# A change to a kernel

A Trainium2 kernel in Tile. Each change is traced through the code before it is run; then its result is given, and at the end why.

## The inputs

From the reference program:

~~~python
D_MODEL = 1024
BATCH = 1
SEQ = 256
DEPTH = 2
GRID_W = 64
CTX_LEN = 256
N_EVEN = (DEPTH + 1) // 2
N_ODD = DEPTH // 2
HEAD_DIM = 64
ATTN_HEADS = (D_MODEL // 2) // HEAD_DIM
ATTN_KV_HEADS = ATTN_HEADS // 4
ATTN_GROUP = ATTN_HEADS // ATTN_KV_HEADS
WINDOW = 128
ATTN_BLOCK = 128
ROPE_BASE = 10000.0
HGRN_EXPAND = 128
HGRN_WIDTH = D_MODEL // 2
HGRN_HEADS = HGRN_WIDTH // HGRN_EXPAND
HGRN_DK = HGRN_EXPAND
HGRN_DV = HGRN_EXPAND
CHUNK = 64
RET_HEADS = 4
RET_DK = D_MODEL // RET_HEADS
RET_DV = 2 * RET_DK
RET_BASE = 10000.0
FFN_HIDDEN = -(-8 * D_MODEL // (3 * 256)) * 256
A_Q = ATTN_HEADS * HEAD_DIM
A_KV = ATTN_KV_HEADS * HEAD_DIM
EVEN_PARTS = (('a_q', A_Q), ('a_k', A_KV), ('a_v', A_KV), ('b_q', HGRN_WIDTH), ('b_ff', HGRN_WIDTH),
              ('b_fb', HGRN_WIDTH), ('b_i', HGRN_WIDTH), ('b_g', HGRN_WIDTH))
EVEN_IN = A_Q + 2 * A_KV + 5 * HGRN_WIDTH
EVEN_OUT = A_Q + HGRN_HEADS * HGRN_DV
ODD_OUT = RET_HEADS * RET_DV
EPS = 1e-6
DN_HEADS = 8
def setup_inputs(seed=0):
    out = dict(first_inputs(seed))
    for name, value in second_inputs(seed + 1).items():
        if name != "x":
            out[name + "_2"] = value
    return out
def setup_inputs(seed=0):
    import zlib
    import numpy as np
    out = dict(_drawn_inputs(seed))
    spreads = {}
    factors = {'norm_g': 4.031,
     'attn_qk_norm_g': 8.0,
     'attn_sink': 8.0,
     'hgrn_out_norm_g': 8.0,
     'hgrn_lb': 8.0,
     'norm_mix_2': 4.818,
     'dn_norm_2': 7.643,
     'swa_q_norm_2': 8.0,
     'swa_k_norm_2': 8.0,
     'swa_sinks_2': 3.885,
     'norm_ffn_2': 3.041,
     'ffn_conv_b_2': 5.245}
    for name, (base, spread) in spreads.items():
        noise = np.random.default_rng([zlib.crc32(name.encode()), seed]).standard_normal(out[name].shape)
        drawn = base * np.exp(spread * noise) if base else spread * noise
        out[name] = jnp.asarray(drawn.astype(out[name].dtype))
    for name, factor in factors.items():
        out[name] = (out[name] * factor).astype(out[name].dtype)
    return out
~~~

## The kernel

This version passes the check below. Parts that the changes do not touch are left out, as marked.

~~~python
from contextlib import ExitStack, contextmanager
import numpy as np
import concourse.bass as bass
import concourse.tile as tile
from concourse import mybir
from concourse.ap import AP
from concourse._compat import with_exitstack
F32 = mybir.dt.float32
F32R = mybir.dt.float32r
I32 = mybir.dt.int32
AF = mybir.ActivationFunctionType
ALU = mybir.AluOpType
AX = mybir.AxisListType
PSUM = bass.MemoryType.PSUM
P = 128
D = 1024
NEG = -1.0e30
EPS = 1e-6
FFH = 2816
NFB = FFH // P
def _consts():
    c = {}
# ... lines 23 to 38 left out
    c["rmask"] = f(np.tile((np.arange(512) % 64 != 0)[None], (P, 1)))
# ... lines 40 to 43 left out
    for tb in range(2):
# ... lines 45 to 48 left out
    c["pinv"] = np.tile(pinv[None], (P, 1))
    groups = {"even": [k for k in c if k in ("rmask",) or k[:4] in ("acos", "asin")],
              "lev": [k for k in c if k.startswith("lev")]}
    groups["main"] = [k for k in c if not any(k in g for g in groups.values())]
    cols, arrs = {}, {}
    for g, names in groups.items():
        off = 0
        for k in names:
            cols[k] = (off, off + c[k].shape[1])
            off += c[k].shape[1]
        arrs[g] = np.ascontiguousarray(np.concatenate([c[k] for k in names], 1).astype(np.float32))
# ... lines 60 to 77 left out
_COLS, _ARRS = _consts()
def _rev(ap):
    dims = [list(d) for d in ap.ap]
    s, n = dims[-1]
    dims[-1] = [-s, n]
    return AP(ap.tensor, ap.offset + s * (n - 1), dims)
class Net:
    def __init__(self, ctx, tc, I, out):
        self.ctx, self.tc, self.nc, self.I, self.out = ctx, tc, tc.nc, I, out
        self.n = 0
        e = ctx.enter_context
        self.cp = e(tc.tile_pool(name="cp", bufs=1, reuse_waits="tile"))
        self.wp = e(tc.tile_pool(name="wp", bufs=2))
        self.st = e(tc.tile_pool(name="st", bufs=4))
        self.mpool = e(tc.tile_pool(name="mp", bufs=1, reuse_waits="tile"))
        self.gran, self.pool_every = 0, 4
    def t(self, pool, shape, dtype=F32, tag=None, bufs=None):
        self.n += 1
        kw = {} if bufs is None else {"bufs": bufs}
        return pool.tile(list(shape), dtype, tag=tag or f"u{self.n}", name=f"{tag or 'u'}_{self.n}", **kw)
    @contextmanager
    def psum(self, **banks):
        assert sum(banks.values()) == 8
        self.n += 1
        self.banks = banks
        with self.tc.tile_pool(name=f"ps{self.n}", bufs=1, space=PSUM, reuse_waits="tile") as self.ps:
            for tag in ("acc", "mod", "rc", "sm"):
                if tag in banks:
                    self.bank(tag)
            yield
    def bank(self, tag):
        if tag not in self.banks:
            tag = "acc" if tag == "mod" else "sm"
        return self.t(self.ps, [P, 512], tag=tag, bufs=self.banks[tag])
    def acc(self):
        return self.bank("acc")
    def sm(self):
        return self.bank("sm")
    def rc(self):
        return self.bank("rc")
    def sw(self):
        return self.bank("mod")
    def col(self, w=1, tag="col"):
        return self.t(self.st, [P, w], tag=f"{tag}{w}", bufs=8 if w == 1 else 3)
    def const(self, pool, group):
        a = _ARRS[group]
        ct = self.t(pool, a.shape, I32 if a.dtype == np.int32 else F32, tag=f"k_{group}", bufs=1)
        self.nc.sync.dma_start(ct, self.I[f"k_{group}"])
        return ct
    def c(self, name, group=None):
        a, b = _COLS[name]
        return (self.cmain if group is None else group)[:, a:b]
    def rsqrt(self, ss, w, scale):
        v = self.col(w, "rv")
        self.nc.gpsimd.tensor_scalar(v, ss, scale, EPS, ALU.mult, ALU.add)
        r = self.col(w, "rr")
        self.nc.gpsimd.tensor_tensor(r, v, self.neghalf[:, 0:w], ALU.pow)
        return r
    def split(self, hi, lo, src, lo_eng=None):
        self.nc.scalar.copy(hi, src)
        (lo_eng or self.nc.vector).tensor_tensor(lo, src, hi.bitcast(F32), ALU.subtract)
# ... lines 139 to 141 left out
        raw = v(self.t(self.wp, [P, 1024], tag="raw", bufs=4))
# ... lines 143 to 151 left out
    def mm3(self, out, ah, al, bh, bl, start, stop):
        mm = self.nc.tensor.matmul
        mm(out, lhsT=ah, rhs=bh, start=start, stop=False)
        mm(out, lhsT=ah, rhs=bl, start=False, stop=False)
        mm(out, lhsT=al, rhs=bh, start=False, stop=stop)
    def proj_tm(self, h, tbs, w, c0, cw, evac, rows=None, kbs=None, tail=0):
        kbs = list(range(w.shape[0] // P)) if kbs is None else list(kbs)
        per = min(len(kbs), 1024 // cw)
        outer = tail * per >= len(kbs)
        accs = {} if outer else {tb: self.acc() for tb in tbs}
        k0s = list(range(0, len(kbs), per))
        def load(k0):
            ks = kbs[k0:k0 + per]
            if rows is not None:
                srcs = rows(ks, c0, cw)
            else:
                s = w[ks[0] * P:(ks[-1] + 1) * P, c0:c0 + cw].rearrange("(k p) n -> p k n", p=P)
                srcs = [(0, P, 0, len(ks), s)]
            wh, wl = self.wload(srcs, len(ks), cw)
            return [(k, wh[:, j, :], wl[:, j, :]) for j, k in enumerate(ks)]
        def mul(tb, n, k, wh, wl):
            hh, hl = h(k)
            s = slice(n * P, n * P + P)
            self.mm3(accs[tb][:, :cw], hh[:, s], hl[:, s], wh, wl, k == kbs[0], k == kbs[-1])
        cut = len(k0s) - tail
        for k0 in k0s[:cut]:
            for kw in load(k0):
                for n, tb in enumerate(tbs):
                    mul(tb, n, *kw)
        last = [kw for k0 in k0s[cut:] for kw in load(k0)]
        for n, tb in enumerate(tbs):
            if outer:
                accs[tb] = self.acc()
            for kw in last:
                mul(tb, n, *kw)
            evac(tb, accs[tb][:, :cw])
    def proj_narrow(self, h, tbs, w, c0, cw, evac):
        for o in range(0, cw, 256):
            self.proj_tm(h, tbs, w, c0 + o, 256, lambda tb, pa, s=slice(o, o + 256): evac(tb, s, pa), tail=2)
    def wfm(self, w, c0):
        g = []
        for k0 in (0, 4):
            s = w[k0 * P:(k0 + 4) * P, c0:c0 + 256].rearrange("(k p) n -> p k n", p=P)
            g.append(self.wload([(0, P, 0, 4, s)], 4, 256))
        return lambda k: (g[k // 4][0][:, k % 4], g[k // 4][1][:, k % 4])
    def fm_block(self, h, t0, t1, wt, fb, out):
        s = slice(fb * P, fb * P + P)
        mm = self.nc.tensor.matmul
        for k in range(8):
            wh, wl = wt(k)
            hh, hl = h(k)
            mm(out, lhsT=wh[:, s], rhs=hh[:, t0:t1], start=k == 0, stop=False)
            mm(out, lhsT=wh[:, s], rhs=hl[:, t0:t1], start=False, stop=False)
            mm(out, lhsT=wl[:, s], rhs=hh[:, t0:t1], start=False, stop=k == 7)
    def fm_pair(self, h, T, w, c0):
        wt = self.wfm(w, c0)
        for f0 in range(0, 2, 512 // T):
            pa = self.acc().rearrange("p (f t) -> p f t", t=T)
            for f in range(512 // T):
                self.fm_block(h, 0, T, wt, f0 + f, pa[:, f])
            yield slice(f0, f0 + 512 // T), pa
    def setup(self):
        nc, I = self.nc, self.I
        self.cmain = self.const(self.cp, "main")
        self.ident = self.c("ident")
        self.neghalf = self.t(self.cp, [P, 40], tag="neghalf")
        nc.gpsimd.memset(self.neghalf, -0.5)
        self.half = self.t(self.cp, [P, 16], tag="half")
        nc.gpsimd.memset(self.half, 0.5)
        self.ones2 = self.t(self.cp, [P, 2], tag="ones2")
        nc.gpsimd.memset(self.ones2, 1.0)
        rows = self.t(self.wp, [P, 1024], tag="raw", bufs=4)[:96, :P]
        r8 = lambda a: a.rearrange("(k p) -> k p", p=P)
        self.vidx = {}
        at = 0
        def put(key, ap):
            nonlocal at
            n = ap.shape[0]
            nc.sync.dma_start(rows[at:at + n], ap)
            self.vidx[key] = at
            at += n
        put("c", I["c"].rearrange("o (k p) -> (o k) p", p=P))
        put("cc", r8(I["c_ctx"]))
        put("c2", I["c_2"].rearrange("o (k p) -> (o k) p", p=P))
        put("ng", I["norm_g"].rearrange("l s (k p) -> (l s k) p", p=P))
        put("nm", I["norm_mix_2"].rearrange("l (k p) -> (l k) p", p=P))
        put("nf", I["norm_ffn_2"].rearrange("l (k p) -> (l k) p", p=P))
        put("lb", I["hgrn_lb"].rearrange("l (k p) -> (l k) p", p=P))
        pt = self.sm()
        nc.tensor.transpose(pt[:, :at], rows[:at], self.ident[:at, :at])
        self.vc = self.t(self.cp, [P, 96], tag="vcols")
        nc.vector.tensor_copy(self.vc[:, :at], pt[:, :at])
        self.ones = self.t(self.cp, [P, 32], tag="ones")
        nc.gpsimd.memset(self.ones, 1.0)
        sil = self.sil = self.t(self.cp, [P, 24], tag="sil")
        nc.scalar.activation(sil, self.vc[:, 0:24], AF.Silu)
        self.cond = []
        for keys in ((0, 8), (16,)):
            s = self.t(self.cp, [P, 8, 32], tag=f"cond{len(self.cond)}")
            nc.gpsimd.memset(s, 0.0)
            for m, o in enumerate(keys):
                nc.vector.tensor_copy(s[:, :, m], sil[:, o:o + 8])
            self.cond.append(s)
    def vcol(self, key, i, n=8):
        a = self.vidx[key] + i * n
        return self.vc[:, a:a + n]
    def mods(self, w, bias, cond, nm):
        self.n += 1
        cols = self.t(self.mpool, [P, 2, 48], tag="modcols", bufs=4)
        dram = self.tc.dram_tile([nm, 6 * D], F32, name=f"moddram{self.n}")
        return {"w": w, "bias": bias, "cond": cond, "nm": nm, "cols": cols, "dram": dram}
    def mod_round(self, M, r, big=False):
        nc = self.nc
        w, cond = M["w"], M["cond"]
        pa = self.bank("mod")
        gw = 2 if big else 1
        for k in range(8):
            for g in range(0, 4, gw):
                raw = self.t(self.wp, [P, 1024], tag="raw", bufs=4) if big else self.t(self.mpool, [P, 512], tag="mraw", bufs=3)
                c0 = r * 2048 + g * 512
                nc.sync.dma_start(raw, w[k * P:k * P + P, c0:c0 + gw * 512])
                for q in range(gw):
                    nc.tensor.matmul(pa[32 * (g + q):32 * (g + q) + 32], lhsT=cond[:, k, :], rhs=raw[:, q * 512:q * 512 + 512],
                                     start=k == 0, stop=k == 7)
        self.mod_cols(M, r, pa, range(M["nm"]))
    def mod_sums(self, M, r, pool, v):
        nc = self.nc
        pa = self.bank("mod")
        for g in range(4):
            acc = self.t(pool, [P, 512], tag="macc", bufs=2)
            for k in range(8):
                raw = self.t(self.mpool, [P, 512], tag="mraw", bufs=3)
                c0 = r * 2048 + g * 512
                nc.sync.dma_start(raw, M["w"][k * P:k * P + P, c0:c0 + 512])
                if k:
                    nc.vector.scalar_tensor_tensor(acc, raw, v[:, k:k + 1], acc, ALU.mult, ALU.add)
                else:
                    nc.scalar.activation(acc, raw, AF.Copy, scale=v[:, 0:1])
            nc.tensor.matmul(pa[32 * g:32 * g + 32], lhsT=self.ones, rhs=acc, start=True, stop=True)
        self.mod_cols(M, r, pa, range(1))
    def mod_cols(self, M, r, pa, ms):
        nc = self.nc
        bias, cols, dram = M["bias"], M["cols"], M["dram"]
        row = self.t(self.mpool, [P, 512], tag="modrow", bufs=1)
        nc.gpsimd.memset(row, 0.0)
        for m in ms:
            src = bias[r * 2048:r * 2048 + 2048].rearrange("(g n) -> g n", n=512)
            nc.sync.dma_start(self.quads(row, m), src)
        nc.vector.tensor_tensor(row, pa, row, ALU.add)
        if r > 0:
            for m in ms:
                nc.sync.dma_start(dram[m, r * 2048:r * 2048 + 2048].rearrange("(g n) -> g n", n=512), self.quads(row, m))
        pt = self.bank("mod")
        for j in range(4):
            nc.tensor.transpose(pt[:, j * P:j * P + P], row[:, j * P:j * P + P], self.ident)
        v = pt.rearrange("p (j g q) -> p g j q", j=4, q=32)
        for m in ms:
            nc.vector.tensor_copy(cols[:, m, r * 16:r * 16 + 16].rearrange("p (g j) -> p g j", g=4), v[:, :, :, m])
    def quads(self, row, m):
        return row.rearrange("(g q) n -> g q n", q=32)[:, m]
    def modpair(self, cols, m, shift, scale, gain):
        a = self.t(self.mpool, [P, 8], tag="moda", bufs=4)
        self.nc.vector.scalar_tensor_tensor(a, cols[:, m, scale * 8:scale * 8 + 8], 1.0, gain, ALU.add, ALU.mult)
        return a, cols[:, m, shift * 8:shift * 8 + 8]
    def gate(self, pool, dram, m, sec, bufs=1):
        gt = self.t(pool, [P, D], tag="gate", bufs=bufs)
        self.nc.sync.dma_start(gt, dram[m, sec * D:sec * D + D].unsqueeze(0).to_broadcast([P, D]))
        return gt
    def square(self, x, pool, bufs=2):
        junk = self.t(pool, [P, x.shape[-1]], tag="xs", bufs=bufs)
        ss = self.col()
        self.nc.scalar.activation(junk, x, AF.Square, scale=float(D ** -0.5), accum_out=ss)
        return ss
    def norm_fm_rows(self, x, pool, bank="sm", part=EPS):
        nc = self.nc
        if isinstance(x, tuple):
            src, x = x[0], self.t(pool, [P, D], tag="xin", bufs=4)
            nc.sync.dma_start(x, src)
        ss = self.square(x if part is EPS else x[:, 512:], pool)
        rs = self.col(1, "rs")
        nc.gpsimd.tensor_scalar(ss, ss, part, None, ALU.add)
        nc.gpsimd.tensor_tensor(rs, ss, self.neghalf[:, 0:1], ALU.pow)
        diag = self.t(pool, [P, P], tag="diag", bufs=2)
        nc.vector.tensor_scalar(diag, self.ident, rs, None, ALU.mult)
        pts = []
        for half in range(2):
            pt = self.bank(bank)
            for j in range(4):
                k = half * 4 + j
                nc.tensor.matmul(pt[:, j * P:j * P + P], lhsT=x[:, k * P:k * P + P], rhs=diag, start=True, stop=True)
            pts.append(pt)
        return pts
    def norm_fm_cols(self, pts, ab, h, t0, pool):
        nc = self.nc
        a, b = ab
        hh, hl = h
        for half, pt in enumerate(pts):
            hf = self.t(pool, [P, 4, P], tag="hf", bufs=2)
            for j in range(4):
                k = half * 4 + j
                if j % 2:
                    nc.scalar.activation(hf[:, j], pt[:, j * P:j * P + P], AF.Identity, bias=b[:, k:k + 1], scale=a[:, k:k + 1])
                else:
                    nc.vector.tensor_scalar(hf[:, j], pt[:, j * P:j * P + P], a[:, k:k + 1], b[:, k:k + 1], ALU.mult, ALU.add)
# ... lines 356 to 359 left out
        def make(c0, last=False):
            def evac(tb, pa):
                w = pa.shape[-1]
                tmp = self.t(pool, [P, 512], tag="res", bufs=2)[:, :w]
                g = gt[tb // 2 * 2]
                nc.vector.tensor_tensor(tmp, pa, g[:, c0:c0 + w], ALU.mult)
                xc = x[tb][:, c0:c0 + w]
                (nc.vector if last and c0 else nc.gpsimd).tensor_tensor(xc, xc, tmp, ALU.add)
                if last:
                    (self.norm if c0 else self.norm_half)(tb)
            return evac
        return make
    def out_proj(self, h, tbs, w, x, gt, pool, rows=None, kbs=None):
        ev = self.residual(x, gt, pool)
        for c0 in (0, 512):
            self.proj_tm(h, tbs, w, c0, 512, ev(c0, True), rows=rows, kbs=kbs, tail=c0 // 128)
    def fm_tiles(self):
        hi, lo = self.hT
        return (hi, lo), lambda k: (hi[:, k], lo[:, k])
    def open_h(self, pool, T):
        self.T = T
        self.hT = tuple(self.t(pool, [P, 8, T], F32R, tag=nm) for nm in ("hTh", "hTl"))
    def scratch(self, x, ab):
        self.n += 1
        self.nx, self.nab, self.nss = x, ab(), {}
        self.ns = ExitStack()
        self.npool = self.ns.enter_context(self.tc.tile_pool(name=f"nm{self.n}", bufs=1, side="right", reuse_waits="tile"))
    def ffn(self, h, tbs, w_in, w_out, x, gt, follow, conv=None):
        nc, tc = self.nc, self.tc
        T = len(tbs) * P
        if follow:
            self.scratch(*follow)
        with tc.tile_pool(name=f"ff{self.n}", bufs=1, reuse_waits="tile") as pool:
            nb = 6 if T == 512 else 11
            gt = gt(pool)
            groups = [range(0, 6), range(6, 11)] if T == 512 else [range(0, 11)]
            for js in groups:
                hid = {}
                for j in js:
                    hi = self.t(pool, [P, 2, T], F32R, tag="hidh", bufs=nb)
                    lo = self.t(pool, [P, 2, T], F32R, tag="hidl", bufs=nb)
                    hid[j] = (hi, lo)
                    act = self.t(pool, [P, 2, T], tag="act", bufs=2)
                    c = (w_in, j * 256, FFH + j * 256)
                    for part, f, t, pa in self.first_pair(h, tbs, *c, pool, conv) if j == 0 else self.pairs(h, T, *c):
                        a = act[:, f, t]
                        if part == 1:
                            nc.vector.tensor_tensor(a, pa, a, ALU.mult)
                            self.split(hi[:, f, t], lo[:, f, t], a)
                        elif conv is None:
                            nc.scalar.activation(a, pa, AF.Silu)
                        else:
                            cv, cb = conv
                            for n, blk in enumerate(range(2 * j, 2 * j + 2)):
                                nc.vector.tensor_scalar(a[:, n], pa[:, n], cv[:, 2, blk:blk + 1], cb[:, blk:blk + 1], ALU.mult, ALU.add)
                                for s, tap in ((1, 1), (2, 0)):
                                    nc.vector.scalar_tensor_tensor(a[:, n, s:], pa[:, n, :T - s], cv[:, tap, blk:blk + 1], a[:, n, s:], ALU.mult, ALU.add)
                            nc.scalar.activation(a, a, AF.Silu)
                ev = self.residual(x, gt, pool)
                kbs = [2 * j + fb for j in js for fb in range(2)]
                for c0 in (0, 512):
                    end = js[-1] == 10
                    self.proj_tm(lambda k: (hid[k // 2][0][:, k % 2], hid[k // 2][1][:, k % 2]), tbs, w_out, c0, 512,
                                 ev(c0, end and follow is not None), kbs=kbs, tail=4 if end and c0 else 0)
    def pairs(self, h, T, w, *cols):
        for i, c0 in enumerate(cols):
            for fb, pa in self.fm_pair(h, T, w, c0):
                yield i, fb, slice(0, T), pa
    def first_pair(self, h, tbs, w, c0, c1, pool, together):
        nc = self.nc
        T = len(tbs) * P
        banks = [self.rc().rearrange("p (f t) -> p f t", t=T) for _ in range(2)] if together else None
        got = []
        def rows(ks, _, cw):
            return [(0, P, 0, len(ks), w[ks[0] * P:(ks[-1] + 1) * P, c:c + 256].rearrange("(k p) n -> p k n", p=P), slice(i * 256, i * 256 + 256))
                    for i, c in enumerate((c0, c1))]
        def evac(tb, pa):
            raw = self.t(pool, [P, 512], tag="res", bufs=2)
            nc.scalar.copy(raw, pa)
            t = slice(tb * P, tb * P + P)
            pt = None if together else self.sm().rearrange("p (i f t) -> p i f t", i=2, f=2)
            for i in range(2):
                for f in range(2):
                    nc.tensor.transpose(banks[i][:, f, t] if together else pt[:, i, f], raw[:, (2 * i + f) * P:(2 * i + f) * P + P], self.ident)
            got.append((t, pt))
        self.proj_tm(h, tbs, w, 0, 512, evac, rows=rows, tail=4)
        for t, pt in [(slice(0, T), banks)] if together else got:
            for i in range(2):
                yield i, slice(0, 2), t, pt[i] if together else pt[:, i]
    def bcast_rows(self, pool, ap, w, tag):
        r = self.t(pool, [P, w], tag=tag, bufs=1)
        self.nc.sync.dma_start(r, ap.unsqueeze(0).to_broadcast([P, w]))
        return r
    def softmax_rows(self, S, p, nmx, rs, scale, negsink):
        nc = self.nc
        nc.vector.tensor_reduce(nmx, S, AX.X, ALU.max, negate=True)
        nc.vector.tensor_scalar(nmx, nmx, scale, negsink, ALU.mult, ALU.min)
        nc.scalar.activation(p, S, AF.Exp, bias=nmx, scale=scale, accum_out=rs)
    def even(self, h, M, load, follow):
        nc, tc, I = self.nc, self.tc, self.I
        w = I["even_w_in"][0]
        TBS = [0, 1, 2, 3]
        AQ, AK, BQ, BFF, BFB, BI, BG = 0, 512, 768, 1280, 1792, 2304, 2816
        pool = lambda nm, **kw: tc.tile_pool(name=nm, bufs=1, reuse_waits="tile", **kw)
# ... lines 464 to 482 left out
            def gates_in(pair):
                for nm, c0 in (("ff", BFF), ("fb", BFB), ("q", BQ)):
                    st = src[nm, pair] = half(nm)
                    wt = self.wfm(w, c0 + pair * 256)
                    for fb in range(2):
                        pa = self.acc()
                        self.fm_block(h, 0, 512, wt, fb, pa)
                        nc.scalar.activation(st[fb], pa, AF.Copy, scale=0.5 if nm == "q" else 1.0)
# ... lines 491 to 497 left out
                    def ev_kv(tb, c, pa):
                        nc.scalar.copy(raw[tb][:, 512:], pa[:, :P])
                        nc.scalar.copy(av[:, tb], pa[:, P:])
# ... lines 501 to 532 left out
                def ev_g(tb, c, pa):
                    g = gs[tb][:, c]
                    nc.scalar.activation(g, pa, AF.Tanh, scale=0.5)
                    nc.vector.scalar_tensor_tensor(g, g, 1.0, pa, ALU.add, ALU.mult)
                    g2 = g.rearrange("p (h d) -> p h d", d=P)
                    nc.gpsimd.tensor_tensor(g2, g2, gain.unsqueeze(1).to_broadcast([P, 2, P]), ALU.mult)
# ... lines 539 to 551 left out
    def even_out(self, y, M, x, follow):
        nc, tc, I = self.nc, self.tc, self.I
        wo = I["even_w_out"][0]
        def rows(ks, c0, cw):
            r = []
            for i, k in enumerate(ks):
                if k < 4:
                    r.append((0, 64, i, i + 1, wo[k * 64:k * 64 + 64, c0:c0 + cw].unsqueeze(1)))
                    r.append((64, P, i, i + 1, wo[256 + k * 64:256 + k * 64 + 64, c0:c0 + cw].unsqueeze(1)))
                else:
                    r.append((0, P, i, i + 1, wo[k * P:k * P + P, c0:c0 + cw].unsqueeze(1)))
            return r
        self.scratch(x, follow)
        with tc.tile_pool(name="evo", bufs=1, reuse_waits="tile") as rp:
            gates = {2 * m: self.gate(rp, M["dram"], m, 2, 2) for m in range(2)}
            self.out_proj(y, [0, 1, 2, 3], wo, x, gates, rp, rows=rows)
    def hgrn_head(self, hp, ke, imask, hd, raw, lo2, hi2, v):
# ... lines 569 to 573 left out
        T = lambda: self.t(hp, [P, 512], tag="T", bufs=3)
        A = [self.t(hp, [P, 512], tag=f"A{d}{hd % 2}") for d in range(2)]
# ... lines 576 to 587 left out
        for d, kk in enumerate(sig):
            C = T() if d else C0
# ... lines 590 to 599 left out
            E = T()
# ... lines 601 to 615 left out
        for d in range(2):
            S = self.rc()
# ... lines 618 to 646 left out
        for n0 in (0, 4):
            U = [self.rc() for _ in range(2)]
# ... lines 649 to 667 left out
        for tb in range(4):
# ... lines 669 to 682 left out
        rs = self.rsqrt(ss, 4, 1.0 / P)
        nc.vector.tensor_tensor(tb3(sig[1]), tb3(o), rs.unsqueeze(2).to_broadcast([P, 4, P]), ALU.mult)
        yield
    def even_prep(self, ap, ke, raw, qT, kT):
        nc, I = self.nc, self.I
        gain = self.t(ap, [P, 10, 64], tag="qkg")
# ... lines 689 to 691 left out
        for tb in (2, 3, 0, 1):
# ... lines 693 to 730 left out
    def even_attention(self, ap, qT, kT, av, tbs):
        nc, tc, I = self.nc, self.tc, self.I
# ... lines 733 to 737 left out
        def scores(tb, g0, kv):
# ... lines 739 to 742 left out
            for g in range(2):
                S = self.sm()[:, :nk]
# ... lines 745 to 774 left out
        before = None
        for u in [(tb, g0, kv) for tb in tbs for g0 in (0, 2) for kv in range(2)]:
# ... lines 777 to 779 left out
            before = now
            yield
        output(*before)
    def load_x(self, pool, src, tag):
        r = []
        for tb in range(2):
            xt = self.t(pool, [P, D], tag=f"{tag}{tb}")
            self.nc.sync.dma_start(xt, src[tb * P:tb * P + P])
            r.append(xt)
        return r
    def norm_half(self, tb):
        if tb < len(self.nx):
            ss = self.square(self.nx[tb][:, :512], self.npool)
            self.nc.gpsimd.tensor_scalar(ss, ss, EPS, None, ALU.add)
            self.nss[tb] = ss
    def norm(self, tb):
        if tb < len(self.nx):
            pts = self.norm_fm_rows(self.nx[tb], self.npool, part=self.nss[tb])
            self.norm_fm_cols(pts, self.nab[tb // 2], self.hT, tb * P, self.npool)
    def normed(self):
        self.ns.close()
        return self.fm_tiles()[1]
    def layer_even(self, M, load):
        I = self.I
        TBS = [0, 1, 2, 3]
        cols = M["cols"]
        src = [I[nm][0, tb * P:tb * P + P] for nm in ("x", "ctx") for tb in range(2)]
        self.scratch([(a,) for a in src], lambda: None)
        pts = [self.norm_fm_rows(a, self.npool, banks) for a, banks in zip(self.nx, ("acc", "rc", "sm", "sm"))]
        self.mod_round(M, 0, big=True)
        ab = [self.modpair(cols, m, 0, 1, self.vcol("ng", 0)) for m in range(2)]
        for tb in TBS:
            self.norm_fm_cols(pts[tb], ab[tb // 2], self.hT, tb * P, self.npool)
        return lambda: self.even(self.normed(), M, load, lambda: [self.modpair(cols, m, 3, 4, self.vcol("ng", 1)) for m in range(2)])
    def even_ffn(self, x, M, M1, M2, M3, mp):
        I = self.I
        TBS = [0, 1, 2, 3]
        h = self.normed()
        self.mod_round(M1, 0)
        with self.tc.high_priority(-3000):
            for m, rs in ((M1, (1, 2)), (M2, (0, 1, 2)), (M3, (0, 1, 2))):
                for r in rs:
                    self.mod_sums(m, r, mp, self.sil[:, 0:8] if m is M1 else self.sil[:, 16:24])
        self.ffn(h, TBS, I["ffn_w_in"][0], I["ffn_w_out"][0], x, lambda p: {tb: self.gate(p, M["dram"], tb // 2, 5, 2) for tb in (0, 2)},
                 (x, lambda: [self.modpair(M1["cols"], m, 0, 1, self.vcol("ng", 2)) for m in range(2)]))
    def odd(self, h, x, M):
        nc, tc, I = self.nc, self.tc, self.I
        w, wo = I["odd_w_in"][0], I["odd_w_out"][0]
        TBS = [0, 1, 2, 3]
        with tc.tile_pool(name="od", bufs=1, reuse_waits="tile") as op:
            rope = self.const(op, "rope")
            co, si = rope[:, 0:256], rope[:, 256:512]
            for hp2 in range(2):
                yh = self.t(op, [P, 8, 256], F32R, tag="oyh", bufs=1)
                yl = self.t(op, [P, 8, 256], F32R, tag="oyl", bufs=1)
                for hd in (2 * hp2, 2 * hp2 + 1):
                    dec = self.t(op, [P, 4, 256], tag="dec", bufs=2)
                    nc.sync.dma_start(dec, I["k_dec"][:, hd * 1024:hd * 1024 + 1024].rearrange("p (s t) -> p s t", s=4))
                    v = self.t(op, [P, 4, 512], tag="ov", bufs=2)
                    self.proj_tm(h, TBS, w, 2048 + hd * 512, 512, lambda tb, pa: nc.scalar.copy(v[:, tb], pa), tail=0 if hd else 4)
                    fm = {}
                    for nm, c0, T in (("q", 0, 256), ("k", 1024, 512)):
                        wt = self.wfm(w, c0 + hd * 256)
                        tl = self.t(op, [P, 2, T], tag=f"o{nm}", bufs=2)
                        pas = []
                        for fb in range(2):
                            pa = self.acc()
                            self.fm_block(h, 0, T, wt, fb, pa[:, :T])
                            pas.append(pa)
                        if T == 512:
                            for fb in range(2):
# ... lines 851 to 866 left out
                    for s2 in range(2):
                        S = self.sm()
# ... lines 869 to 875 left out
                    for tb in range(2):
# ... lines 877 to 881 left out
                        nc.scalar.activation(y, o, AF.Square, accum_out=ss)
                        rs = self.rsqrt(ss, 1, 1.0 / 512)
                        nc.vector.scalar_tensor_tensor(y, o, rs, gs[:, tb], ALU.mult, ALU.mult)
                        py = self.sm()
                        for j in range(4):
# ... lines 887 to 889 left out
                if hp2 == 0:
                    gate = self.gate(op, M["dram"], 0, 2)
                else:
                    self.scratch(x[:2], lambda: [self.modpair(M["cols"], 0, 3, 4, self.vcol("ng", 3))])
                ev = self.residual(x, {0: gate}, op)
                for c0 in (0, 512):
                    self.proj_tm(lambda k, a=yh, b=yl: (a[:, k], b[:, k]), [0, 1], wo[hp2 * 1024:hp2 * 1024 + 1024], c0, 512, ev(c0, hp2 > 0),
                                 tail=hp2 * c0 // 128)
    def layer_odd(self, x, M, M1, done, room):
        I = self.I
        h = self.normed()
        done()
        self.odd(h, x, M)
        h = self.normed()
        self.setup2(room("c2"))
        self.open_h(room("h2"), 256)
        self.ffn(h, [0, 1], I["ffn_w_in"][1], I["ffn_w_out"][1], x, lambda p: {0: self.gate(p, M["dram"], 0, 5)},
                 (x[:2], lambda: [self.modpair(M1["cols"], 0, 0, 1, self.vcol("nm", 0))]))
    def setup2(self, cp):
        nc, I = self.nc, self.I
# ... lines 910 to 915 left out
        for i, nm in enumerate(("m_gt", "m_le")):
            nc.vector.tensor_copy(self.swmask[:, i * P:i * P + P], self.c(nm))
        with self.tc.tile_pool(name="s2", bufs=1, reuse_waits="tile") as sp:
# ... lines 919 to 961 left out
    def mixer2(self, h, x, M, l):
        nc, tc, I = self.nc, self.tc, self.I
        w = I["w_in_2"][l]
        TBS = [0, 1]
        Z, AB, SQ, SK, GA, GB = 3072, 4096, 4112, 5136, 5392, 6416
        pool = lambda name, **kw: tc.tile_pool(name=name, bufs=1, reuse_waits="tile", **kw)
        def gates(dst, c0):
            for hf in range(2):
                s = slice(hf * 512, hf * 512 + 512)
                self.proj_tm(h, TBS, w, c0 + hf * 512, 512, lambda tb, pa, s=s: nc.scalar.activation(dst[tb][:, s], pa, AF.Tanh, scale=0.5))
# ... lines 972 to 976 left out
                def ev_k(tb, pa):
                    nc.scalar.copy(sraw[tb][:, 1024:], pa[:, :256])
                    nc.vector.tensor_copy(dn.abr[:, tb], pa[:, 256:])
                def kab(ks, c0, cw):
                    r = lambda a, n: w[ks[0] * P:(ks[-1] + 1) * P, a:a + n].rearrange("(k p) n -> p k n", p=P)
                    return [(0, P, 0, len(ks), r(SK, 256), slice(0, 256)), (0, P, 0, len(ks), r(AB, 16), slice(256, 272))]
# ... lines 983 to 1017 left out
                def ev_z(tb, pa, hf=hf):
                    g = gz[tb][:, hf * 512:hf * 512 + 512].rearrange("p (h d) -> p h d", d=P)
                    pz = pa.rearrange("p (h d) -> p h d", d=P)
                    nc.scalar.activation(g, pz, AF.Tanh, scale=0.5)
                    nc.vector.scalar_tensor_tensor(g, g, 1.0, pz, ALU.add, ALU.mult)
                    nc.gpsimd.tensor_tensor(g, g, gain.unsqueeze(1).to_broadcast([P, 4, P]), ALU.mult)
# ... lines 1024 to 1039 left out
                        def ev_b(tb, pa, hf=hf):
                            c = yb[tb][:, hf * 512:hf * 512 + 512]
                            nc.vector.scalar_tensor_tensor(c, c, 1.0, pa, ALU.add, ALU.mult)
# ... lines 1043 to 1047 left out
                def ev_a(tb, pa, hf=hf):
                    c = yb[tb][:, hf * 512:hf * 512 + 512]
                    a = ga[tb][:, hf * 512:hf * 512 + 512]
                    nc.vector.scalar_tensor_tensor(a, a, 1.0, pa, ALU.add, ALU.mult)
                    nc.gpsimd.tensor_tensor(a, a, c, ALU.add)
                    pt = self.sm()
                    for j in range(4):
                        nc.tensor.transpose(pt[:, j * P:j * P + P], a[:, j * P:j * P + P], self.ident)
                    s = slice(tb * P, tb * P + P)
                    self.split(mh[:, hf * 4:hf * 4 + 4, s], ml[:, hf * 4:hf * 4 + 4, s], pt.rearrange("p (j t) -> p j t", t=P))
# ... lines 1058 to 1064 left out
        nc, I = self.nc, self.I
# ... lines 1066 to 1074 left out
        for tb in range(2):
# ... lines 1076 to 1106 left out
    def swa(self, ap, sraw, heads, out):
# ... lines 1108 to 1110 left out
        def queries(tb, kv):
            qh, ql = (self.t(ap, [P, 4, P], F32R, tag=nm, bufs=2) for nm in ("sqh", "sql"))
            pq = self.sm()
            for j in range(4):
                h0 = (kv * 8 + 2 * j) * 64
                nc.tensor.transpose(pq[:, j * P:j * P + P], sraw[tb][:, h0:h0 + P], self.ident)
            self.split(qh, ql, pq.rearrange("p (h t) -> p h t", t=P))
            return qh, ql
        def scores(tb, kv, gg, qh, ql):
# ... lines 1120 to 1125 left out
            for g0 in range(0, 4, per):
                S = self.sm()
                mask = (self.swmask[:, 256 - nk:] if tb else self.swmask[:, P:]).unsqueeze(1).to_broadcast([P, per, nk])
                nc.tensor.matmul(S, lhsT=self.identr, rhs=mask, start=True, stop=False)
                for j in range(per):
                    for i, (q, k) in enumerate(((qh, kTh), (qh, kTl), (ql, kTh))):
                        nc.tensor.matmul(S[:, j * nk:j * nk + nk], lhsT=q[r, g0 + j], rhs=k[r, kv, 0:nk],
                                         start=False, stop=j == per - 1 and i == 2)
# ... lines 1134 to 1138 left out
                for j in range(per):
                    g = g0 + j
                    nc.scalar.activation(Pm[:, g], S3[:, j], AF.Exp, bias=nmx[:, g:g + 1], scale=qso[:, g:g + 1], accum_out=rsum[:, g:g + 1])
            nc.vector.tensor_tensor(es, so, nmx, ALU.add)
            nc.scalar.activation(es, es, AF.Exp)
# ... lines 1144 to 1160 left out
        before = None
        for tb in range(2):
            for kv in range(2):
                q = queries(tb, kv)
                for gg in range(2):
# ... lines 1166 to 1168 left out
                    before = now
                    yield
        output(*before)
    def layer2(self, x, l, M, M1):
        I, cols = self.I, M["cols"]
        self.mixer2(self.normed(), x, M, l)
        h = self.normed()
        fcv = self.convs[l][1]
        self.ffn(h, [0, 1], I["w_up_2"][l], I["w_down_2"][l], x, lambda p: {0: self.gate(p, M["dram"], 0, 5)},
                 M1 and (x, lambda: [self.modpair(M1["cols"], 0, 0, 1, self.vcol("nm", l + 1))]), conv=(fcv[:, 0:3], fcv[:, 3]))
    def run(self):
        tc, nc, I = self.tc, self.nc, self.I
        with ExitStack() as right:
            pool = lambda st, name: st.enter_context(tc.tile_pool(name=name, bufs=1, side="right", reuse_waits="tile"))
            cx, h1 = ExitStack(), ExitStack()
            with self.psum(acc=2, sm=3, rc=2, mod=1):
                self.setup()
                M = [self.mods(I["mod_w"][l], I["mod_b"][l], self.cond[0], 2) for l in range(2)]
                M += [self.mods(I["w_ada_2"][l], I["b_ada_2"][l], self.cond[1], 1) for l in range(2)]
                self.open_h(h1.enter_context(tc.tile_pool(name="h1", bufs=1, reuse_waits="tile")), 512)
                even = self.layer_even(M[0], lambda: self.load_x(pool(right, "xp"), I["x"][0], "x") + self.load_x(pool(cx, "cx"), I["ctx"][0], "c"))
                even = even()
                x = next(even)
            with self.psum(acc=4, sm=3, mod=1), h1, cx:
                next(even, None)
                with tc.tile_pool(name="ma", bufs=1, reuse_waits="tile") as mp:
                    self.even_ffn(x, *M, mp)
                    self.layer_odd(x, M[1], M[2], cx.close, lambda nm: pool(right, nm))
            with self.psum(acc=3, sm=2, rc=2, mod=1):
                self.layer2(x[:2], 0, M[2], M[3])
                self.layer2(x[:2], 1, M[3], None)
                for tb in range(2):
                    nc.sync.dma_start(self.out[0, tb * P:tb * P + P], x[tb])
class Delta:
    def __init__(self, net, pool, h, w, l):
        self.net, self.nc, self.op, self.h, self.w, self.l = net, net.nc, pool, h, w, l
        net.n += 1
        self.ldram = net.tc.dram_tile([P, 1024], F32, name=f"ldram{net.n}")
        self.tdram = [net.tc.dram_tile([P, 256], F32, name=f"tdram{net.n}_{i}") for i in range(2)]
        self.cols8 = {nm: net.t(pool, [P, 2, 8], tag=f"d{nm}")
                      for nm in ("beta", "g", "gc", "neg", "k1", "kss", "ke", "tj", "sq", "kp", "qe")}
        self.gl = net.t(pool, [P, 8, 2, 2], tag="dgl")
        self.abr = net.t(pool, [P, 2, 16], tag="abr")
        self.kf, self.kT, self.wT, self.q = ([net.t(pool, [P, 4, P], tag=f"{nm}{pr}") for pr in range(4)] for nm in ("kf", "kT", "wT", "q"))
        self.W, self.LT, self.R = ([net.t(pool, [P, 4, 64], tag=f"{nm}{pr}") for pr in range(4)] for nm in ("W", "LT", "R"))
    def B(self, tag, bufs=2, pool=None):
        return self.net.t(pool or self.op, [P, 4, P], tag=tag, bufs=bufs)
    def pr8(self, nm, pr):
        return self.cols8[nm][:, :, 2 * pr:2 * pr + 2].rearrange("p t h -> p h t")
    @staticmethod
    def u3(a):
        return a.rearrange("p (u t) -> p u t", t=P)
    @staticmethod
    def uc(a):
        return a[:, :256].rearrange("p (u t) -> p u t", t=64)
    def chunks(self, out, l, r):
        for u in range(4):
            for c in range(2):
                s = slice(c * 64, c * 64 + 64)
                self.nc.tensor.matmul(out[s, u * 64:u * 64 + 64], lhsT=l(u, s), rhs=r(u, s), start=True, stop=True)
        return self.uc(out)
    @staticmethod
    def u4(a):
        return a.rearrange("p (h b) t -> p h b t", b=2)
    def wide(self, nm, pr, n=P):
        return self.pr8(nm, pr).unsqueeze(3).to_broadcast([P, 2, 2, n])
    def gates(self):
        net, nc, I, l = self.net, self.nc, self.net.I, self.l
# ... lines 1237 to 1239 left out
        wide = lambda v: v.unsqueeze(1).to_broadcast([P, 2, 8])
        nc.scalar.activation(beta, self.abr[:, :, 8:], AF.Tanh, scale=0.5)
        nc.vector.tensor_scalar(beta, beta, 0.5, 0.5, ALU.mult, ALU.add)
        nc.vector.tensor_tensor(a, self.abr[:, :, :8], wide(db), ALU.add)
        nc.scalar.activation(e, a, AF.Abs)
        nc.scalar.activation(e, e, AF.Exp, scale=-1.0)
# ... lines 1246 to 1252 left out
        for i, nm in enumerate(("tri", "blk")):
            for tb in range(2):
                nc.tensor.matmul(pg[:, i * 16 + tb * 8:i * 16 + tb * 8 + 8], lhsT=net.c(nm), rhs=g[:, tb], start=True, stop=True)
        for tb in range(2):
# ... lines 1257 to 1268 left out
        dcv, _ = net.convs[self.l]
        for _, pa in net.fm_pair(self.h, 256, self.w, c0 + pair * 256):
# ... lines 1271 to 1279 left out
    def row_sums(self, pr, G):
        for u in range(4):
            hd, tb = 2 * pr + u // 2, u % 2
            self.nc.tensor.matmul(G[:, u * P:u * P + P], lhsT=self.cols8["g"][:, tb, hd:hd + 1].to_broadcast([P, P]),
                                  rhs=self.net.c("tri"), start=True, stop=True)
        return self.u3(G)
    def keys(self, pr):
# ... lines 1287 to 1303 left out
        G = self.chunks(net.rc(), lambda u, s: self.cols8["g"][s, hd(u)[0], hd(u)[1]:hd(u)[1] + 1].to_broadcast([64, 64]), lambda u, s: net.c("trc")[s])
# ... lines 1305 to 1337 left out
    def levels(self, vp, prs):
        net, nc, u3, u4 = self.net, self.nc, self.u3, self.u4
        R, LT = self.R, self.LT
# ... lines 1341 to 1356 left out
        for pr in prs:
            F = self.full[pr % 2]
# ... lines 1359 to 1380 left out
    def values(self, pr):
        net, nc, u3, u4 = self.net, self.nc, self.u3, self.u4
        vf = self.B("tmp")
        self.conv_silu(2048, pr, vf, nc.vector)
        vp = net.sm()
        for u in range(4):
            nc.tensor.transpose(vp[:, u * P:u * P + P], vf[:, u], net.ident)
        nc.vector.tensor_tensor(u4(self.kf[pr]), u4(u3(vp)), self.wide("sq", pr), ALU.mult)
# ... lines 1389 to 1391 left out
        for tb in range(2):
# ... lines 1393 to 1435 left out
    def turn(self, ys):
        net, nc = self.net, self.nc
        hi, lo = ([net.t(self.op, [P, 2, 2, P], F32R, tag=f"{nm}{pr}") for pr in range(4)] for nm in ("kT", "q"))
        for tb, g, y in ys:
            py = net.sm()
            for i in range(4):
                nc.tensor.transpose(py[:, i * P:i * P + P], y[:, i], net.ident)
            for j in range(2):
                v = py[:, j * 256:j * 256 + 256].rearrange("p (h t) -> p h t", t=P)
                net.split(hi[2 * g + j][:, :, tb], lo[2 * g + j][:, :, tb], v)
        flat = lambda a, i: a[:, i].rearrange("p b t -> p (b t)")
        return lambda k: (flat(hi[k // 2], k % 2), flat(lo[k // 2], k % 2))
@with_exitstack
def tile_net(ctx: ExitStack, tc: tile.TileContext, ins, out: bass.AP):
    Net(ctx, tc, ins, out).run()
_INS = ["x", "c", "ctx", "c_ctx", "mod_w", "mod_b", "norm_g", "ffn_w_in", "ffn_w_out", "even_w_in", "even_w_out",
# ... lines 1452 to 1455 left out
def kernel(**inputs):
# ... lines 1457 to 1464 left out
    for key, a in arrays.items():
        ins[key[3:-5]] = nc.dram_tensor(key, a.shape, mybir.dt.from_np(a.dtype), kind="ExternalInput").ap()
    out = nc.dram_tensor("out_0_dram", (1, 256, D), F32, kind="ExternalOutput").ap()
# ... lines 1468 to 1472 left out
~~~

## The check

Each version is built for the chip and then run in the instruction-level simulator with its race detector on. The run must end, and the outputs must be finite and agree with the reference within bounds. A version can fail by a data race, a semaphore race, a deadlock, NaN or inf, wrong values, a read of memory that it has not written, or a refusal by the build. The simulator fills memory that was never written with NaN and refuses most reads of bytes that still belong to an earlier tile. Tile gives a tile its slot at its first write; tiles of one tag take their slots in the order in which the code first writes them, while other ready work may be reordered; a deadlock over slots is found when the kernel is built. The race detector takes semaphore waits and drains, with what follows from them, as order. Queue order serves between TensorE's matmuls and transposes, except in the row-tile case below; on another engine it does not order a compute instruction's write after an earlier compute instruction's read, whatever the distance. It also counts as data races, when nothing orders them, two engines on one PSUM bank and 32-partition quadrant, reads included; two matmuls from different row tiles of one tiling mode into one bank and quadrant; and two Pool instructions in which different Q7 cores both read or both write the same 16 partitions, the cores being counted from each operand's start partition. A wait on an engine's compute instruction covers its earlier compute instructions. Most reads of SBUF or PSUM bytes last written under another tensor's name are refused, padding included.

## Change 1, to the kernel above

~~~diff
--- before.py
+++ after.py
@@ -1,4 +1,5 @@
 from contextlib import ExitStack, contextmanager
+from itertools import chain
 import numpy as np
 import concourse.bass as bass
 import concourse.tile as tile
@@ -241,17 +242,20 @@
         nc.tensor.transpose(pt[:, :at], rows[:at], self.ident[:at, :at])
         self.vc = self.t(self.cp, [P, 96], tag="vcols")
         nc.vector.tensor_copy(self.vc[:, :at], pt[:, :at])
-        self.ones = self.t(self.cp, [P, 32], tag="ones")
-        nc.gpsimd.memset(self.ones, 1.0)
-        sil = self.sil = self.t(self.cp, [P, 24], tag="sil")
+        self.ones = self.t(self.cp, [P, 2, 32], tag="ones")
+        nc.gpsimd.memset(self.ones, 0.0)
+        for m in range(2):
+            nc.gpsimd.memset(self.ones[:, m, m:m + 1], 1.0)
+        sil = self.t(self.cp, [P, 24], tag="sil")
         nc.scalar.activation(sil, self.vc[:, 0:24], AF.Silu)
-        self.cond = []
+        self.cond, self.vs = [], []
         for keys in ((0, 8), (16,)):
             s = self.t(self.cp, [P, 8, 32], tag=f"cond{len(self.cond)}")
             nc.gpsimd.memset(s, 0.0)
             for m, o in enumerate(keys):
                 nc.vector.tensor_copy(s[:, :, m], sil[:, o:o + 8])
             self.cond.append(s)
+            self.vs.append([sil[:, o:o + 8] for o in keys])
     def vcol(self, key, i, n=8):
         a = self.vidx[key] + i * n
         return self.vc[:, a:a + n]
@@ -259,7 +263,7 @@
         self.n += 1
         cols = self.t(self.mpool, [P, 2, 48], tag="modcols", bufs=4)
         dram = self.tc.dram_tile([nm, 6 * D], F32, name=f"moddram{self.n}")
-        return {"w": w, "bias": bias, "cond": cond, "nm": nm, "cols": cols, "dram": dram}
+        return {"w": w, "bias": bias, "cond": self.cond[cond], "vs": self.vs[cond], "nm": nm, "cols": cols, "dram": dram}
     def mod_round(self, M, r, big=False):
         nc = self.nc
         w, cond = M["w"], M["cond"]
@@ -274,21 +278,29 @@
                     nc.tensor.matmul(pa[32 * (g + q):32 * (g + q) + 32], lhsT=cond[:, k, :], rhs=raw[:, q * 512:q * 512 + 512],
                                      start=k == 0, stop=k == 7)
         self.mod_cols(M, r, pa, range(M["nm"]))
-    def mod_sums(self, M, r, pool, v):
+    def mod_sums(self, M, r, pool):
         nc = self.nc
         pa = self.bank("mod")
+        vs = M["vs"][:M["nm"] if r == 0 else 1]
         for g in range(4):
-            acc = self.t(pool, [P, 512], tag="macc", bufs=2)
+            accs = [self.t(pool, [P, 512], tag=f"macc{m}", bufs=2 - m) for m in range(len(vs))]
             for k in range(8):
                 raw = self.t(self.mpool, [P, 512], tag="mraw", bufs=3)
                 c0 = r * 2048 + g * 512
                 nc.sync.dma_start(raw, M["w"][k * P:k * P + P, c0:c0 + 512])
-                if k:
-                    nc.vector.scalar_tensor_tensor(acc, raw, v[:, k:k + 1], acc, ALU.mult, ALU.add)
-                else:
-                    nc.scalar.activation(acc, raw, AF.Copy, scale=v[:, 0:1])
-            nc.tensor.matmul(pa[32 * g:32 * g + 32], lhsT=self.ones, rhs=acc, start=True, stop=True)
-        self.mod_cols(M, r, pa, range(1))
+                for v, acc in zip(vs, accs):
+                    if k:
+                        nc.vector.scalar_tensor_tensor(acc, raw, v[:, k:k + 1], acc, ALU.mult, ALU.add)
+                    else:
+                        nc.scalar.activation(acc, raw, AF.Copy, scale=v[:, 0:1])
+            for m, acc in enumerate(accs):
+                nc.tensor.matmul(pa[32 * g:32 * g + 32], lhsT=self.ones[:, m], rhs=acc, start=m == 0, stop=m == len(accs) - 1)
+            if g == 3:
+                self.mod_cols(M, r, pa, range(len(vs)))
+            yield
+    def fill(self, n):
+        for _ in range(n):
+            next(self.todo, None)
     def mod_cols(self, M, r, pa, ms):
         nc = self.nc
         bias, cols, dram = M["bias"], M["cols"], M["dram"]
@@ -399,6 +411,7 @@
                     hi = self.t(pool, [P, 2, T], F32R, tag="hidh", bufs=nb)
                     lo = self.t(pool, [P, 2, T], F32R, tag="hidl", bufs=nb)
                     hid[j] = (hi, lo)
+                    self.fill(1 if T == 512 else 2)
                     act = self.t(pool, [P, 2, T], tag="act", bufs=2)
                     c = (w_in, j * 256, FFH + j * 256)
                     for part, f, t, pa in self.first_pair(h, tbs, *c, pool, conv) if j == 0 else self.pairs(h, T, *c):
@@ -815,11 +828,7 @@
         I = self.I
         TBS = [0, 1, 2, 3]
         h = self.normed()
-        self.mod_round(M1, 0)
-        with self.tc.high_priority(-3000):
-            for m, rs in ((M1, (1, 2)), (M2, (0, 1, 2)), (M3, (0, 1, 2))):
-                for r in rs:
-                    self.mod_sums(m, r, mp, self.sil[:, 0:8] if m is M1 else self.sil[:, 16:24])
+        self.todo = chain.from_iterable(self.mod_sums(m, r, mp) for m, rs in ((M1, (0, 1, 2)), (M2, (0, 1, 2)), (M3, (0, 1, 2))) for r in rs)
         self.ffn(h, TBS, I["ffn_w_in"][0], I["ffn_w_out"][0], x, lambda p: {tb: self.gate(p, M["dram"], tb // 2, 5, 2) for tb in (0, 2)},
                  (x, lambda: [self.modpair(M1["cols"], m, 0, 1, self.vcol("ng", 2)) for m in range(2)]))
     def odd(self, h, x, M):
@@ -837,6 +846,7 @@
                     nc.sync.dma_start(dec, I["k_dec"][:, hd * 1024:hd * 1024 + 1024].rearrange("p (s t) -> p s t", s=4))
                     v = self.t(op, [P, 4, 512], tag="ov", bufs=2)
                     self.proj_tm(h, TBS, w, 2048 + hd * 512, 512, lambda tb, pa: nc.scalar.copy(v[:, tb], pa), tail=0 if hd else 4)
+                    self.fill(4)
                     fm = {}
                     for nm, c0, T in (("q", 0, 256), ("k", 1024, 512)):
                         wt = self.wfm(w, c0 + hd * 256)
@@ -1183,8 +1193,8 @@
             cx, h1 = ExitStack(), ExitStack()
             with self.psum(acc=2, sm=3, rc=2, mod=1):
                 self.setup()
-                M = [self.mods(I["mod_w"][l], I["mod_b"][l], self.cond[0], 2) for l in range(2)]
-                M += [self.mods(I["w_ada_2"][l], I["b_ada_2"][l], self.cond[1], 1) for l in range(2)]
+                M = [self.mods(I["mod_w"][l], I["mod_b"][l], 0, 2) for l in range(2)]
+                M += [self.mods(I["w_ada_2"][l], I["b_ada_2"][l], 1, 1) for l in range(2)]
                 self.open_h(h1.enter_context(tc.tile_pool(name="h1", bufs=1, reuse_waits="tile")), 512)
                 even = self.layer_even(M[0], lambda: self.load_x(pool(right, "xp"), I["x"][0], "x") + self.load_x(pool(cx, "cx"), I["ctx"][0], "c"))
                 even = even()
~~~

### Trace

1. Hunks in diff order.
 - Import: `chain` is added.
 - `setup`: `self.ones` goes from [P, 32] to [P, 2, 32], zeroed, then column m of block m is set to 1. `self.sil` becomes local, and `self.vs` holds its 8-column slices.
 - `mods`: takes an index for `cond`, and the record gains `vs`.
 - `mod_sums`: becomes a generator yielding once per g, with one accumulator per vector (tags `macc0` bufs 2, `macc1` bufs 1), one or two matmuls per quadrant of the `mod` bank, and `mod_cols` at g == 3. `fill` is new.
 - `ffn`: `self.fill(1 if T == 512 else 2)` inside the j loop.
 - `even_ffn`: `self.mod_round(M1, 0)` and the low-priority loop are replaced by the lazy `self.todo`.
 - `odd`: `self.fill(4)` per head.
 - `run`: passes indices 0 and 1.

2. Is the new `ones` right? `memset(self.ones, 0.0)` writes all 64 columns, then [P, 1] memsets hit flat columns 0 and 33. Both are Pool writes to SBUF, ordered by Tile's tracking of overlapping writes. `self.ones[:, m]` is a [P, 32] stationary operand with a single one, at column m. Row 32g+m of the bank therefore gets the partition sum of accumulator m. Every byte of `ones` is written before the first matmul. Closed.

3. Is accumulation in the quadrant sound? For two vectors, m=0 has start=True, stop=False, and m=1 has start=False, stop=True. Both write 32 partitions at 32g and the same 512 columns. The Trainium skill's PSUM page says the first flag clears bits over the bank times the quadrants written, so g=1 leaves g=0's quadrant alone, and the second matmul adds. With one vector, start and stop are both True. All 128 partitions are written after g=3, so `tensor_tensor(row, pa, row, ALU.add)` reads only written words. Closed.

4. Does `mod` (one bank) deadlock across yields? `pa` gets its slot at g=0's matmul and is held until `mod_cols` reads it. `pt = self.bank("mod")` is first written afterwards, and the next generator's `pa` after that. In this phase `psum(acc=4, sm=3, mod=1)` nothing else printed takes `mod`, since `first_pair` there uses `sm` (conv None). `raw` (`mraw`, 3 slots) is released after its one or two readers; `macc1`, with one slot, after its matmul. No wait points backward. Closed.

5. How many steps exist, and when do they run? Three records × 3 rounds × 4 = 36. Even `ffn` has j = 0..10 with T == 512, giving 11. `odd` has four heads × 4 = 16, total 27. The odd layer's `ffn` asks for 2 per j: 29, 31, 33, 35, then the 36th at j=4. Later calls in `layer2` hit `next(self.todo, None)`, a no-op. All 36 run inside `with tc.tile_pool(name="ma"...)`, so `mp` is still open.

6. Do consumers come after producers? M1 r=1 is steps 5 to 8 and r=2 is 9 to 12. The `odd` gate (section 2, in r=1) is traced after head 1's fill, at step 19. `modpair(M["cols"], 0, 3, 4, ...)` needs sections 3 and 4, that is r=1 and r=2; it comes after all 27 steps. M2 r=0 is steps 13 to 16, used by the odd layer's `ffn` after step 27. M3 r=0 ends at step 28, and it is used in `layer2`. These close. What remains is M1 r=0, steps 1 to 4, used by even `ffn`'s `follow`.

7. When is M1's section 0/1 read? `even_ffn` passes `(x, lambda: [self.modpair(M1["cols"], m, 0, 1, ...) ...])`. `ffn` begins with `if follow: self.scratch(*follow)`, before the pool, the groups loop and any `fill`. Is the lambda stored or called? `scratch` has `self.nx, self.nab, self.nss = x, ab(), {}`: it is called there. So `modpair` is issued at once, with `scalar_tensor_tensor(a, cols[:, m, 8:16], 1.0, gain, ...)` for m=0 and 1.

8. Who wrote `M1["cols"][:, m, 8:16]` by then? `mods` only calls `self.t(... "modcols", bufs=4)`, with no memset. `mod_cols` is the only printed writer of `cols`, reached through `mod_round` or `mod_sums`. In the first phase `layer_even` runs `mod_round(M, 0, big=True)` with M[0] only. The part of `even` between is left out, but it is given M[0] alone as its `M`. The old `self.mod_round(M1, 0)` wrote columns 0 to 15 of both m before `ffn`; it is gone. `self.todo` is an unstarted `chain.from_iterable`, and its first `next` is the `fill` at j=0, after `scratch`. `mod_cols` for M1 r=0 is traced only on the fourth `next`, at j=3.

9. Can reordering rescue it? Dependencies come from access order in the code. A read traced before a write makes the write wait for the read, not the reverse. The tile has had no first write at the read, hence no filled slot. So the read meets never-written memory on every schedule; if it were let through, `a` would be built from NaN-filled or foreign bytes and carried by `norm_fm_cols` into `hT`.

10. Remaining: space. `mp` grows from two to three 2 KiB slots and `ones` by 128 bytes; the total cannot be formed. `self.sil` has no other printed use, and `sil` slices in `vs` remain live in `cp`. The new Pool memsets and Vector ops have legal SBUF operands.

11. Forecast: steps 7 to 9 give the fault, certain on every schedule: the shift and scale columns of M1 are read by `modpair` before anything writes them. NaN would only be its consequence, and the read of unwritten memory is met first. The other places close.

Verdict before the run: it reads memory that it has not written, or goes out of bounds (chance of passing: 4 in 100).

### Result

The version read memory that it had not written, or went out of bounds.

~~~text
RuntimeError: Attempt to read data for sbuf tensor modcols_20_111 (id: 17) accessed memory that's uninitialized
~~~

## Trying a fix

Steps 7 and 8 found this: `modcols_20_111` is an unwritten `modcols` tile that `modpair` reads inside `scratch`. A repair must trace M1's first four steps before `self.ffn`; `even_ffn` is the place, since it leaves `scratch`'s other callers, partly left out, alone.

~~~diff
--- before.py
+++ after.py
@@ -830,4 +830,5 @@
         h = self.normed()
         self.todo = chain.from_iterable(self.mod_sums(m, r, mp) for m, rs in ((M1, (0, 1, 2)), (M2, (0, 1, 2)), (M3, (0, 1, 2))) for r in rs)
+        self.fill(4)
         self.ffn(h, TBS, I["ffn_w_in"][0], I["ffn_w_out"][0], x, lambda p: {tb: self.gate(p, M["dram"], tb // 2, 5, 2) for tb in (0, 2)},
                  (x, lambda: [self.modpair(M1["cols"], m, 0, 1, self.vcol("ng", 2)) for m in range(2)]))
~~~

Four steps end M1 round 0 with `mod_cols`, which writes columns 0 to 15 for both m before `modpair` reads them. The other 32 steps stay spread: 15 are done after the even `ffn`, 31 after `odd`, 36 at j=2 of the next `ffn`, so every later consumer gains four steps. No tile is added, and the failing version evidently got through its build. A changed schedule or a value fault hidden so far is the remaining risk. Chance of passing: 90 in 100.

The patched version passed the check.

The pass confirms that tracing M1's round 0 ahead of `scratch` closes the fault; the patched version was not run on a chip. It cures the order and silences nothing. It gives up the lazy spread of four of the 36 steps. "Every later consumer gains four steps" is too wide: the consumers in `layer2` find all 36 steps done with or without the patch. "A repair must trace M1's first four steps before `self.ffn`" is too strong: deferring `ab()` until `norm` needs `self.nab` would also put the read after the write.

## Why change 1 failed

A read traced ahead of a write is not made to wait for it; the write waits for the read. That a read of unwritten memory fails is in the check's statement, and the message reports such a read; the order comes from the code. Before the change, the eager `self.mod_round(M1, 0)` stood ahead of `self.ffn(...)` and protected the read.

On a chip (not run) the scale would be built from leftover SBUF bytes and corrupt the normalised input.

The trace in hindsight. Steps 7 to 9 decided it. The counts of step 5 recompute for the failing version; in the patched version the 36th step moves from j = 4 to j = 2 of the odd layer's `ffn`.

Step 6 holds too: in `odd`, `self.scratch` with sections 3 and 4 follows four heads' fills, and M1 takes steps 1 to 12, M2 13 to 24 and M3 25 to 36, so M3's round 0 is 25 to 28.

Step 8 rested partly on the left-out part of `even`; the result settles it.

Step 11 is false about the shift. The instruction in `modpair` reads only the scale columns 8 to 15; the shift columns are returned as a slice and first read in `norm_fm_cols`, which `norm` calls after all eleven fills of the even `ffn`, and so after the fourth step at j = 3 has written them.

To carry over. When eager work is replaced by a generator advanced later, find each reader of its result and the line where it is evaluated, including lambdas that a helper calls at once, and compare that with the `next` that completes the write.
